# A change to a kernel

A Trainium2 kernel in Tile for eight cores. Each change is traced through the code before it is run; then its result is given, and at the end why.

## The inputs

From the reference program:

~~~python
D_MODEL = 2048
BATCH = 1
SEQ = 512
DEPTH = 2
MIX_WIDTH = 2048
CONV_WIDTH = 1024
CONV_KERNEL = 31
MOBA_HEADS = 8
MOBA_HEAD_DIM = 128
MOBA_WIDTH = MOBA_HEADS * MOBA_HEAD_DIM
MOBA_BLOCK = 256
MOBA_TOPK = 3
MOBA_QCHUNK = 32
EVEN_IN = 3 * CONV_WIDTH + 4 * MOBA_WIDTH
DSA_HEADS = 16
DSA_HEAD_DIM = 128
DSA_WIDTH = DSA_HEADS * DSA_HEAD_DIM
Q_LORA = 512
KV_LORA = 256
IDX_HEADS = 16
IDX_DIM = 64
DSA_TOPK_MAX = 256
DSA_QCHUNK = 128
ODD_IN = Q_LORA + KV_LORA + IDX_DIM + IDX_HEADS + DSA_WIDTH
N_EVEN = (DEPTH + 1) // 2
N_ODD = DEPTH // 2
EPS = 1e-6
kernel_name = 'hybrid_conformer_moba_dsa_block'
_drawn_inputs = setup_float32
def setup_float32(seed: int = 0) -> dict:
    key = jax.random.key(0)
    ks = jax.random.split(key, 24)
    f32 = jnp.float32
    out_mult = (2.0 * DEPTH) ** -0.5
    def w(k, shape, fan_in, mult=1.0):
        return jax.random.normal(k, shape, f32) * (mult * fan_in ** -0.5)
    def gain(k, shape):
        return 1.0 + 0.02 * jax.random.normal(k, shape, f32)
    def bias(k, shape):
        return 0.02 * jax.random.normal(k, shape, f32)
    return {
        'x': jax.random.normal(ks[0], (BATCH, SEQ, D_MODEL), f32),
        'even_norm': gain(ks[1], (N_EVEN, D_MODEL)),
        'even_w_in': w(ks[2], (N_EVEN, D_MODEL, EVEN_IN), D_MODEL),
        'even_b_glu': bias(ks[3], (N_EVEN, 2 * CONV_WIDTH)),
        'even_w_dw': w(ks[4], (N_EVEN, CONV_KERNEL, CONV_WIDTH), CONV_KERNEL),
        'even_b_dw': bias(ks[5], (N_EVEN, CONV_WIDTH)),
        'even_conv_ln_g': gain(ks[6], (N_EVEN, CONV_WIDTH)),
        'even_conv_ln_b': bias(ks[7], (N_EVEN, CONV_WIDTH)),
        'even_w_pw': w(ks[8], (N_EVEN, CONV_WIDTH, CONV_WIDTH), CONV_WIDTH),
        'even_b_pw': bias(ks[9], (N_EVEN, CONV_WIDTH)),
        'even_w_out': w(ks[10], (N_EVEN, MIX_WIDTH, D_MODEL), MIX_WIDTH, out_mult),
        'odd_norm': gain(ks[11], (N_ODD, D_MODEL)),
        'odd_w_in': w(ks[12], (N_ODD, D_MODEL, ODD_IN), D_MODEL),
        'odd_q_norm': gain(ks[13], (N_ODD, Q_LORA)),
        'odd_w_qb': w(ks[14], (N_ODD, Q_LORA, DSA_WIDTH), Q_LORA),
        'odd_kv_norm': gain(ks[15], (N_ODD, KV_LORA)),
        'odd_w_uk': w(ks[16], (N_ODD, DSA_HEADS, DSA_HEAD_DIM, KV_LORA), DSA_HEAD_DIM),
        'odd_w_uv': w(ks[17], (N_ODD, DSA_HEADS, KV_LORA, DSA_HEAD_DIM), KV_LORA),
        'odd_w_iq': w(ks[18], (N_ODD, Q_LORA, IDX_HEADS * IDX_DIM), Q_LORA),
        'odd_ik_ln_g': gain(ks[19], (N_ODD, IDX_DIM)),
        'odd_ik_ln_b': bias(ks[20], (N_ODD, IDX_DIM)),
        'odd_w_out': w(ks[21], (N_ODD, DSA_WIDTH, D_MODEL), DSA_WIDTH, out_mult),
        'final_norm': gain(ks[22], (D_MODEL,)),
    }
def setup_float32(seed=0):
    import zlib
    import numpy as np
    out = dict(_drawn_inputs(seed))
    spreads = {}
    factors = {'even_norm': 8.0,
     'even_b_glu': 8.0,
     'even_b_dw': 8.0,
     'even_conv_ln_g': 8.0,
     'even_conv_ln_b': 8.0,
     'even_b_pw': 8.0,
     'odd_norm': 6.607,
     'odd_q_norm': 8.0,
     'odd_kv_norm': 8.0,
     'odd_ik_ln_g': 8.0,
     'odd_ik_ln_b': 8.0,
     'final_norm': 2.824}
    for name, (base, spread) in spreads.items():
        noise = np.random.default_rng([zlib.crc32(name.encode()), seed]).standard_normal(out[name].shape)
        drawn = base * np.exp(spread * noise) if base else spread * noise
        out[name] = jnp.asarray(drawn.astype(out[name].dtype))
    for name, factor in factors.items():
        out[name] = (out[name] * factor).astype(out[name].dtype)
    return out
def setup_inputs():
    return {k: jnp.asarray(v).astype(jnp.bfloat16) for k, v in setup_float32(0).items()}
~~~

## The kernel

This version passes the check below. Parts that the changes do not touch are left out, as marked.

~~~python
from contextlib import ExitStack
from concourse import bass, mybir
from concourse.kernels.custom_comms.mesh import tile_mesh_alltoall_device
F32 = mybir.dt.float32
BF = mybir.dt.bfloat16
F16 = mybir.dt.float16
AF = mybir.ActivationFunctionType
OP = mybir.AluOpType
AX = mybir.AxisListType
G8 = [list(range(8))]
T, D, P = 512, 2048, 128
EPS = 1e-6
NEG = -1.0e30
TOPK = 128
NB = 9
SC = 128.0 ** -0.5
def input_shard_spec():
    return {}
def kernel(tc, ins, outs):
    nc = tc.nc
    out = outs[0]
    x = ins["x"]
# ... lines 23 to 25 left out
    ds = bass.ds
    def own(n, base=0):
        return ds(pid * n + base, n)
    with ExitStack() as st:
        sb = st.enter_context(tc.sbuf_pool(name="sb", bufs=1))
# ... lines 31 to 33 left out
        def acc():
            return ps.tile([P, 512], F32, name="acc", tag="acc")
        def small(shape, dt=F32):
            return pt.tile(shape, dt, name="sm", tag="sm")
        def tpb(shape, dt=BF):
            return pt.tile(shape, dt, name="tp", tag="tp")
        def tmp(tag, shape=None, dt=F32):
            return wk.tile(shape or [P, 512], dt, name="t" + tag, tag=tag)
        streams = iter(range(64))
        def allgather(d, s, pat):
            with tc.collective(replica_groups=G8, shared_outs=[d], sems=1, stream="x%d" % next(streams)) as cc:
                (sem,) = cc.sems
                inc = cc.remote_dma_broadcast_einops(d, s, remote_sem=sem, repeat=pat)
                cc.wait_inc(sem, inc, acquire=[d])
        def a2a(d, s):
            tile_mesh_alltoall_device(tc, d, s, replica_groups=G8, stream="x%d" % next(streams))
        idf = sb.tile([P, P], F32, name="idf")
# ... lines 51 to 53 left out
        idb = sb.tile([P, P], BF, name="idb")
        nc.vector.tensor_copy(idb[:], idf[:])
        vga = sb.tile([16, P], BF, name="vga")
        nc.sync.dma_start(out=vga[:], in_=ins["even_norm"][0, :].rearrange("(k p) -> k p", p=P))
        vec = sb.tile([P, P], BF, name="vec")
        nc.vector.memset(vec[:], 0.0)
        xr = sb.tile([P, 4, 4, 512], BF, name="xr", tag="A")
        wa = sb.tile([P, 16, 2, P], BF, name="wa", tag="E")
# ... lines 62 to 71 left out
        GO, QN, KN, DW, B0, B1, BD, LG, LB, BP, IG, IB = 0, 16, 20, 22, 53, 54, 55, 56, 64, 72, 80, 81
        def vrow(name, c0, n):
            nc.gpsimd.dma_start(out=vec[c0:c0 + n, :], in_=ins[name][0, :].rearrange("(k p) -> k p", p=P))
        nc.gpsimd.dma_start(out=vec[B0:B0 + 1, :], in_=ins["even_b_glu"][0:1, own(P)])
# ... lines 76 to 86 left out
        wr = sb.tile([P, 5, 16, P], BF, name="wr", tag="B")
# ... lines 88 to 90 left out
        xown = sb.tile([64, 2048], BF, name="xown", tag="XO")
        nc.sync.dma_start(out=xown[:], in_=x[0, own(64), :])
        wpw = sb.tile([P, 8, 1024], BF, name="wpw", tag="A")
        nc.sync.dma_start(out=wpw[:], in_=ins["even_w_pw"][0, :, :].rearrange("(k p) f -> p k f", p=P))
        wo = {}
        for tag, k0, n in (("W0", 8, 4), ("W1", 12, 4), ("W2", 0, 4), ("W3", 4, 2), ("E", 6, 2)):
            w_ = sb.tile([P, n, 2048], BF, name="wo" + tag, tag=tag)
# ... lines 98 to 100 left out
        wqb = sb.tile([P, 4, 256], BF, name="wqb")
        nc.sync.dma_start(out=wqb[:], in_=ins["odd_w_qb"][0, :, own(256)].rearrange("(k p) f -> p k f", p=P))
        wuk = sb.tile([P, 2, 256], BF, name="wuk")
        nc.sync.dma_start(out=wuk[:], in_=ins["odd_w_uk"][0, own(2), :, :].rearrange("h d c -> d h c"))
        wuv = sb.tile([P, 2, 2, P], BF, name="wuv")
        nc.sync.dma_start(out=wuv[:].rearrange("p h c d -> p (h c) d"),
                          in_=ins["odd_w_uv"][0, own(2), :, :].rearrange("h (c p) d -> p (h c) d", p=P))
        fnb = sb.tile([P, 256], BF, name="fnb")
        nc.sync.dma_start(out=fnb[:], in_=ins["final_norm"][own(256)].unsqueeze(0).broadcast_to([P, 256]))
        idh = sb.tile([P, P], F16, name="idh")
        nc.vector.tensor_copy(idh[:], idf[:])
        nidb = sb.tile([P, P], BF, name="nidb")
        nc.vector.tensor_scalar(nidb[:], idf[:], NEG, None, OP.mult)
        onesf = sb.tile([P, 1], F32, name="onesf")
        nc.vector.memset(onesf[:], 1.0)
        nhalf = sb.tile([P, 8], F32, name="nhalf")
        nc.vector.memset(nhalf[:], -0.5)
        cau = sb.tile([P, P], BF, name="cau")
        nc.gpsimd.memset(cau[:], 0.0)
        nc.gpsimd.affine_select(out=cau[:], in_=cau[:], compare_op=OP.is_ge, fill=1.0, base=0,
                                pattern=[[1, P]], channel_multiplier=-1)
        band = sb.tile([64, 960], F32, name="band", tag="PT")
        nc.gpsimd.memset(band[:], 0.0)
        nc.gpsimd.affine_select(out=band[:], in_=band[:], compare_op=OP.is_ge, fill=NEG, base=448,
                                pattern=[[-1, 960]], channel_multiplier=1)
        cb = sb.tile([64, 512], F32, name="cb")
        nc.gpsimd.tensor_copy(cb[:], band[:, ds(448 - pid * 64, 512)])
        i2 = sb.tile([P, 64], F32, name="i2")
        nc.vector.tensor_add(i2[:], idf[:, 0:64], idf[:, 64:128])
        steps = sb.tile([64, NB + 1], F32, name="steps")
        for i in range(NB + 1):
            nc.gpsimd.memset(steps[:, i:i + 1], 2.0 ** -(i + 1))
        iota8 = sb.tile([64, 8], F32, name="iota8")
        for i in range(8):
            nc.gpsimd.memset(iota8[:, i:i + 1], float(i))
        gap_ = tpb([P, 16])
        nc.tensor.transpose(gap_[:], vga[:], idb[0:16, 0:16])
        vg = sb.tile([P, 16], F32, name="vg")
        nc.vector.tensor_copy(vg[:], gap_[:])
        def bcast(v4, dst_ps, nt=4, np=P):
            for t in range(nt):
                nc.tensor.matmul(dst_ps[:, t * np:(t + 1) * np], lhsT=v4[:, t:t + 1].broadcast_to([np, P]),
                                 rhs=idf[0:np, 0:np], start=True, stop=True)
        def rsqrt(dst, src, n, np=P):
            nc.gpsimd.tensor_tensor(dst, src, nhalf[0:np, 0:n], OP.pow)
        def split(hi, lo, src):
            nc.scalar.copy(hi, src)
            nc.vector.tensor_tensor(lo, src, hi, OP.subtract)
        xh = sb.tile([P, 16, 512], BF, name="xh", tag="C")
        xl = sb.tile([P, 16, 512], BF, name="xl", tag="D")
        sq = sb.tile([P, 4, 4], F32, name="sq")
        one = sb.tile([P, 4], F32, name="one")
        sqat = (4, 7, 10, 13)
        av, ag = acc(), acc()
        for c in range(4):
            for kk in range(4):
                k = 4 * c + kk
                tp = tpb([P, 512])
                for t in range(4):
                    nc.tensor.transpose(tp[:, t * P:(t + 1) * P], xr[:, c, t, kk * P:(kk + 1) * P], idb[:])
                nc.scalar.activation(xh[:, k, :], tp[:], AF.Copy, scale=vg[:, k:k + 1])
                nc.vector.scalar_tensor_tensor(xl[:, k, :], tp[:], vg[:, k:k + 1], xh[:, k, :], OP.mult, OP.subtract)
                for j, a in enumerate((av, ag)):
                    nc.tensor.matmul(a[:], lhsT=wa[:, k, j, :], rhs=xh[:, k, :], start=(k == 0), stop=False)
                    nc.tensor.matmul(a[:], lhsT=wa[:, k, j, :], rhs=xl[:, k, :], start=False, stop=(k == 15))
                if k in sqat:
                    b_ = sqat.index(k)
                    nc.vector.tensor_tensor(one[:, b_:b_ + 1], xh[:, k, 0:1], xh[:, k, 0:1], OP.is_equal)
                    for t in range(4):
                        junk = tmp("junk", [P, 512], BF)
                        nc.scalar.activation(junk[:], xr[:, b_, t, :], AF.Square, scale=one[:, b_:b_ + 1],
                                             accum_out=sq[:, t, b_:b_ + 1])
        ms = sb.tile([P, 4], F32, name="ms")
        nc.vector.tensor_reduce(ms[:], sq[:], AX.X, OP.add)
        nc.vector.tensor_scalar(ms[:], ms[:], 1.0 / D, EPS, OP.mult, OP.add)
        rs1 = sb.tile([P, 4], F32, name="rs1")
        rsqrt(rs1[:], ms[:], 4)
        rp = small([P, 512])
        bcast(rs1, rp)
        r1 = sb.tile([P, 512], F32, name="r1", tag="R")
        nc.scalar.copy(r1[:], rp[:])
        vp = tpb([P, P])
        nc.tensor.transpose(vp[:], vec[:], idb[:])
        vt = sb.tile([P, P], F32, name="vt")
        nc.vector.tensor_copy(vt[:], vp[:])
        def col(i, n=P):
            return vt[0:n, i:i + 1]
        def vb(c0, n, w=64):
            return vt[:, c0:c0 + n].unsqueeze(2).broadcast_to([P, n, w])
        hb1 = sb.tile([P, 1], F32, name="hb1")
        nc.vector.tensor_scalar(hb1[:], col(B1), 0.5, None, OP.mult)
        dwh = sb.tile([P, 31], F32, name="dwh")
        nc.vector.tensor_scalar(dwh[:], vt[:, DW:DW + 31], 0.5, None, OP.mult)
        bph = sb.tile([P, 8], F32, name="bph")
        nc.vector.tensor_scalar(bph[:], vt[:, BP:BP + 8], 0.5, None, OP.mult)
        u = sb.tile([P, 542], F32, name="u", tag="U")
# ... lines 197 to 199 left out
        th = tmp("f32b")
        nc.scalar.activation(th[:], tg[:], AF.Tanh, bias=hb1[:], scale=0.5)
        tv = tmp("f32a")
        nc.vector.tensor_tensor(tv[:], av[:], r1[:], OP.mult)
        nc.vector.tensor_scalar(tv[:], tv[:], col(B0), None, OP.add)
        nc.vector.scalar_tensor_tensor(u[:, 30:542], th[:], 1.0, tv[:], OP.add, OP.mult)
        def proj(j):
            a = acc()
            for k in range(16):
                nc.tensor.matmul(a[:], lhsT=wr[:, j, k, :], rhs=xh[:, k, :], start=(k == 0), stop=False)
                nc.tensor.matmul(a[:], lhsT=wr[:, j, k, :], rhs=xl[:, k, :], start=False, stop=(k == 15))
            return a
        pv = proj(0)
        vT = sb.tile([P, 512], F32, name="vT", tag="vT")
        nc.vector.tensor_tensor(vT[:], pv[:], r1[:], OP.mult)
        pk = proj(1)
        kT = sb.tile([P, 512], F32, name="kT", tag="kT")
        nc.vector.tensor_tensor(kT[:], pk[:], r1[:], OP.mult)
        y = sb.tile([P, 512], F32, name="y", tag="Y")
        yb_ = sb.tile([P, 512], F32, name="yb_", tag="gat")
        nc.scalar.activation(yb_[:], u[:, 0:512], AF.Identity, bias=col(BD), scale=dwh[:, 0:1])
        for k in range(1, 8):
            tk = tmp("f32b")
            nc.scalar.activation(tk[:], u[:, k:k + 512], AF.Copy, scale=dwh[:, k:k + 1])
            nc.gpsimd.tensor_tensor(yb_[:], yb_[:], tk[:], OP.add)
        nc.vector.tensor_scalar(y[:], u[:, 8:520], dwh[:, 8:9], None, OP.mult)
        for k in range(9, 31):
            nc.vector.scalar_tensor_tensor(y[:], u[:, k:k + 512], dwh[:, k:k + 1], y[:], OP.mult, OP.add)
        nc.vector.tensor_tensor(y[:], y[:], yb_[:], OP.add)
        yt = sb.tile([P, 8, 64], F32, name="yt", tag="yt")
        a2a(yt[:], y[:].rearrange("p (s q) -> p s q", s=8))
        pq = proj(2)
        qT = sb.tile([P, 512], F32, name="qT", tag="qT")
        nc.vector.scalar_tensor_tensor(qT[:], pq[:], SC, r1[:], OP.mult, OP.mult)
        def gate2(a, r, dst):
            z = tmp("f32a")
            nc.vector.tensor_tensor(z[:], a[:], r, OP.mult)
            t_ = tmp("f32b")
            nc.scalar.activation(t_[:], z[:], AF.Tanh, scale=0.5)
            nc.vector.scalar_tensor_tensor(dst, t_[:], 1.0, z[:], OP.add, OP.mult)
        vps = tpb([P, 4, P], F32)
        for t in range(4):
            nc.tensor.transpose(vps[:, t, :], vT[:, t * P:(t + 1) * P], idf[:])
        vn = sb.tile([P, 4, P], F32, name="vn", tag="vn")
        nc.scalar.copy(vn[:], vps[:])
        pes = []
        for t in range(4):
# ... lines 247 to 251 left out
            mx = wk.tile([P, 1], F32, name="mx", tag="mx")
            nc.vector.tensor_reduce(mx[:], s[:, 0:w], AX.X, OP.max, negate=True)
            pe = sb.tile([P, w], F32, name="pe%d" % t, tag=("pe0", "yas", "pe2", "ybr")[t])
            sm = wk.tile([P, 1], F32, name="smm", tag="smm")
# ... lines 256 to 260 left out
        gb = sb.tile([P, 512], F32, name="gb", tag="g0")
# ... lines 262 to 268 left out
        mu = sb.tile([64, 2], F32, name="mu")
        nc.vector.tensor_scalar(mu[:], ys[:], 1.0 / 1024, None, OP.mult)
        va = sb.tile([64, 2], F32, name="va")
# ... lines 272 to 274 left out
        cf1 = sb.tile([64, 2], F32, name="cf1")
# ... lines 276 to 278 left out
        ga = sb.tile([P, 512], F32, name="ga", tag="g1")
        gate2(pag, r1[:], ga[:])
        gat = sb.tile([P, 8, 64], F32, name="gat", tag="gat")
        a2a(gat[:], ga[:].rearrange("p (s q) -> p s q", s=8))
        w2a = sb.tile([P, 8, 848], BF, name="w2a", tag="C")
        w2b = sb.tile([P, 8, 848], BF, name="w2b", tag="D")
        wlt = sb.tile([P, 8192], BF, name="wlt", tag="B")
# ... lines 286 to 290 left out
        w2g = wlt[:, 4096:8192].rearrange("p (k f) -> p k f", k=16)
# ... lines 292 to 303 left out
        hh = sb.tile([P, 8, 2, 64], BF, name="hh", tag="hh")
        split(hh[:, :, 0, :], hh[:, :, 1, :], hf[:])
        PT = sb.tile([P, 4, 512], F32, name="PT", tag="PT")
# ... lines 307 to 317 left out
        ybs = sb.tile([P, 8, 2, 64], BF, name="ybs", tag="ybs")
        split(ybs[:, :, 0, :], ybs[:, :, 1, :], yf[:].rearrange("p (s q) -> p s q", s=8))
        ybr = sb.tile([P, 8, 2, 64], BF, name="ybr", tag="ybr")
# ... lines 321 to 330 left out
        yas = sb.tile([P, 8, 2, 64], BF, name="yas", tag="yas")
# ... lines 332 to 339 left out
        x2 = sb.tile([64, 2048], F32, name="x2", tag="PT")
        ssx = sb.tile([64, 4], F32, name="ssx")
        xx = sb.tile([64, 2, 8, 2, 256], BF, name="xx", tag="W0")
        for c in range(4):
# ... lines 344 to 349 left out
            nc.vector.tensor_tensor(x2[:, cs], xa[c][0:64, :], lo_[:], OP.add)
            junk = tmp("junk", [P, 512], BF)
            nc.scalar.activation(junk[0:64, :], x2[:, cs], AF.Square, accum_out=ssx[:, c:c + 1])
            xv = x2[:, cs].rearrange("q (s f) -> q s f", s=2)
            nc.scalar.copy(xx[:, 0, 2 * c:2 * c + 2, 0, :], xv)
            nc.gpsimd.tensor_tensor(xx[:, 0, 2 * c:2 * c + 2, 1, :], xv, xx[:, 0, 2 * c:2 * c + 2, 0, :], OP.subtract)
        xo = sb.tile([P, 16, 2, 64], BF, name="xo", tag="E")
        xhs = sb.tile([P, 16, 64], BF, name="xhs", tag="yt")
        xall = sb.tile([P, 2, 8, 8, 64], BF, name="xall", tag="W2")
        for g in range(2):
            xp = small([P, 8, 64])
            for k in range(8):
                nc.tensor.transpose(xp[:, k, :], x2[:, (8 * g + k) * P:(8 * g + k + 1) * P], idf[0:64, 0:64])
            xg = tmp("f32a", [P, 8, 64])
            nc.vector.tensor_tensor(xg[:], xp[:], vb(GO + 8 * g, 8), OP.mult)
            split(xo[:, 8 * g:8 * g + 8, 0, :], xo[:, 8 * g:8 * g + 8, 1, :], xg[:])
            nc.scalar.copy(xhs[:, 8 * g:8 * g + 8, :], xg[:])
            allgather(xall[:, g, :, :, :].rearrange("p r k q -> p r (k q)"),
                      xhs[:, 8 * g:8 * g + 8, :].rearrange("p k q -> p (k q)"), "R p f -> S p R f")
        zA, zB = acc(), acc()
        z = sb.tile([64, 848], F32, name="z")
        for a, c0, c1 in ((zA, 0, 512), (zB, 512, 848)):
            n = c1 - c0
            for k in range(16):
                w_ = (w2a if k < 8 else w2b)[:, k % 8, :]
                nc.tensor.matmul(a[:, 0:n], lhsT=xo[:, k, :, :].rearrange("p h q -> p (h q)"), rhs=w_[:, c0:c1],
                                 start=(k == 0), stop=(k == 15))
            zl = tmp("f32b", [64, 512])
            nc.scalar.copy(zl[:, 0:n], a[64:128, 0:n])
            nc.vector.tensor_tensor(z[:, c0:c1], a[0:64, 0:n], zl[:, 0:n], OP.add)
        cqp = small([P, 4, 64])
        for k in range(4):
            nc.tensor.transpose(cqp[:, k, :], z[:, k * P:(k + 1) * P], idf[0:64, 0:64])
        cqg = sb.tile([P, 4, 64], F32, name="cqg", tag="gat")
        nc.vector.tensor_tensor(cqg[:], cqp[:], vb(QN, 4), OP.mult)
        cqs = sb.tile([P, 2, 4, 64], BF, name="cqs", tag="hh")
        split(cqs[:, 0, :, :], cqs[:, 1, :, :], cqg[:])
        gps = [acc(), None]
        def gate_mm(h, k0, k1):
            if gps[h] is None:
                gps[h] = acc()
            for k in range(k0, k1):
                nc.tensor.matmul(gps[h][:], lhsT=w2g[:, k, h * P:(h + 1) * P], rhs=xall[:, k // 8, :, k % 8, :],
                                 start=(k == 0), stop=(k == 15))
        gate_mm(0, 0, 16)
        tsv = sb.tile([64, 5], F32, name="tsv")
        jk = tmp("junk", [P, 512], BF)
        nc.scalar.activation(jk[0:64, 0:64], z[:, 768:832], AF.Square, accum_out=tsv[:, 2:3])
        nc.vector.tensor_reduce(tsv[:, 3:4], z[:, 768:832], AX.X, OP.add)
        nc.vector.tensor_reduce(tsv[:, 4:5], ssx[:], AX.X, OP.add)
        jk = tmp("junk", [P, 512], BF)
        nc.scalar.activation(jk[0:64, 0:256], z[:, 512:768], AF.Square, accum_out=tsv[:, 1:2])
        jk = tmp("junk", [P, 512], BF)
        nc.scalar.activation(jk[0:64, :], z[:, 0:512], AF.Square, accum_out=tsv[:, 0:1])
        vv = sb.tile([64, 4], F32, name="vv")
        nc.vector.tensor_scalar(vv[:, 3:4], tsv[:, 4:5], 1.0 / D, EPS, OP.mult, OP.add)
        ex = sb.tile([64, 1], F32, name="ex")
        nc.vector.tensor_scalar(ex[:], vv[:, 3:4], EPS, None, OP.mult)
        ikm = sb.tile([64, 2], F32, name="ikm")
        nc.vector.tensor_scalar(ikm[:, 0:1], tsv[:, 3:4], 1.0 / 64, None, OP.mult)
        nc.vector.tensor_tensor(ikm[:, 1:2], ikm[:, 0:1], ikm[:, 0:1], OP.mult)
        nc.vector.scalar_tensor_tensor(vv[:, 2:3], tsv[:, 2:3], 1.0 / 64, ikm[:, 1:2], OP.mult, OP.subtract)
        nc.vector.scalar_tensor_tensor(vv[:, 2:3], vv[:, 2:3], 0.0, ex[:], OP.max, OP.add)
        tc4 = sb.tile([64, 5], F32, name="tc4")
        rsqrt(tc4[:, 2:4], vv[:, 2:4], 2, 64)
        nc.vector.scalar_tensor_tensor(vv[:, 0:1], tsv[:, 0:1], 1.0 / 512, ex[:], OP.mult, OP.add)
        nc.vector.scalar_tensor_tensor(vv[:, 1:2], tsv[:, 1:2], 1.0 / 256, ex[:], OP.mult, OP.add)
        rsqrt(tc4[:, 0:2], vv[:, 0:2], 2, 64)
        nc.vector.scalar_tensor_tensor(tc4[:, 4:5], ikm[:, 0:1], -1.0, tc4[:, 2:3], OP.mult, OP.mult)
        ikn = sb.tile([64, 64], F32, name="ikn")
        nc.vector.tensor_scalar(ikn[:], z[:, 768:832], tc4[:, 2:3], tc4[:, 4:5], OP.mult, OP.add)
        ikp = small([64, 64])
        nc.tensor.transpose(ikp[:], ikn[:], idf[0:64, 0:64])
        ikf = sb.tile([64, 64], F32, name="ikf")
        nc.vector.tensor_scalar(ikf[:], ikp[:], col(IG, 64), col(IB, 64), OP.mult, OP.add)
        iks = sb.tile([P, 2, 64], BF, name="iks")
        nc.vector.tensor_copy(iks[0:64, 0, :], ikf[:])
        nc.scalar.copy(iks[64:128, 0, :], ikf[:])
        nc.vector.tensor_tensor(iks[0:64, 1, :], ikf[:], iks[0:64, 0, :], OP.subtract)
        nc.gpsimd.memset(iks[64:128, 1, :], 0.0)
        ika = sb.tile([P, 8, 2, 64], BF, name="ika", tag="kT")
        allgather(ika[:].rearrange("p r a q -> p r (a q)"), iks[:].rearrange("p a q -> p (a q)"), "R p f -> S p R f")
        iwv = sb.tile([P, 8], F32, name="iwv")
        iwr = z[:, 832:848].rearrange("q (m h) -> q m h", h=2)
        nc.vector.tensor_copy(iwv[0:64, :], iwr[:, :, 0])
        nc.vector.tensor_copy(iwv[64:128, :], iwr[:, :, 1])
        iwa = sb.tile([P, 8], F32, name="iwa")
        nc.scalar.activation(iwa[:], iwv[:], AF.Abs)
        iws = sb.tile([P, 8], F32, name="iws")
        nc.scalar.activation(iws[:], iwv[:], AF.Sign)
        iq2 = sb.tile([P, 8, 2, 64], BF, name="iq2", tag="vT")
        for g in range(2):
            iqp = small([P, 4, 64])
            ms_ = slice(4 * g, 4 * g + 4)
            for m in range(4):
                for k in range(4):
                    for l in range(2):
                        nc.tensor.matmul(iqp[:, m, :], lhsT=wiq[:, k, (4 * g + m) * P:(4 * g + m + 1) * P],
                                         rhs=cqs[:, l, k, :], start=(k == 0 and l == 0), stop=(k == 3 and l == 1))
            for h in range(2):
                src = iqp[h * 64:(h + 1) * 64, :, :]
                nc.scalar.copy(iq2[0:64, ms_, h, :], src)
                nc.vector.tensor_tensor(iq2[64:128, ms_, h, :], src, iq2[0:64, ms_, h, :], OP.subtract)
        zn = sb.tile([64, 768], F32, name="zn", tag="XO")
        nc.scalar.activation(zn[:, 0:512], z[:, 0:512], AF.Copy, scale=tc4[:, 0:1])
        nc.scalar.activation(zn[:, 512:768], z[:, 512:768], AF.Copy, scale=tc4[:, 1:2])
        lnp = small([P, 6, 64])
        for k in range(6):
            nc.tensor.transpose(lnp[:, k, :], zn[:, k * P:(k + 1) * P], idf[0:64, 0:64])
        lat = sb.tile([P, 6, 64], F16, name="lat")
        nc.vector.tensor_tensor(lat[:], lnp[:], vb(QN, 6), OP.mult)
        r2p = small([P, 64])
        bcast(tc4[:, 3:4], r2p, 1, 64)
        r2o = sb.tile([P, 64], F32, name="r2o")
        nc.scalar.copy(r2o[:], r2p[:])
        lata = sb.tile([P, 8, 6, 64], F16, name="lata", tag="PT")
        allgather(lata[:].rearrange("p r k q -> p r (k q)"), lat[:].rearrange("p k q -> p (k q)"), "R p f -> S p R f")
        r2a = sb.tile([P, 8, 64], F32, name="r2a", tag="R")
        allgather(r2a[:], r2o[:], "R p f -> S p R f")
        gate_mm(1, 0, 8)
        sacc = sb.tile([P, 512], F32, name="sacc", tag="Y")
        for m in range(8):
            a = acc()
            nc.tensor.matmul(a[:], lhsT=iq2[:, m, :, :].rearrange("p h q -> p (h q)"), rhs=ika[:, :, 0, :],
                             start=True, stop=False)
            nc.tensor.matmul(a[:], lhsT=iq2[:, m, :, :].rearrange("p h q -> p (h q)"), rhs=ika[:, :, 1, :],
                             start=False, stop=True)
            rl = tmp("f32a")
            nc.scalar.activation(rl[:], a[:], AF.Relu, scale=iwa[:, m:m + 1])
            if m == 0:
                nc.vector.tensor_scalar(sacc[:], rl[:], iws[:, 0:1], None, OP.mult)
            else:
                nc.vector.scalar_tensor_tensor(sacc[:], rl[:], iws[:, m:m + 1], sacc[:], OP.mult, OP.add)
        sp = acc()
        nc.tensor.matmul(sp[0:64, :], lhsT=i2[:], rhs=sacc[:], start=True, stop=True)
        gate_mm(1, 8, 16)
        sc = sb.tile([64, 512], F32, name="sc", tag="qT")
        nc.vector.tensor_tensor(sc[:], sp[0:64, :], cb[:], OP.add)
        gm = sb.tile([64, P], F32, name="gm")
        nc.vector.tensor_reduce(gm[:], sc[:].rearrange("q (c p) -> q p c", c=4), AX.X, OP.max)
        lo = sb.tile([64, 1], F32, name="lo")
        nc.vector.tensor_reduce(lo[:], gm[:], AX.X, OP.min)
        nc.vector.tensor_scalar(lo[:], lo[:], -1.0e29, None, OP.max)
        m8 = sb.tile([64, 8], F32, name="m8")
        nc.vector.max(out=m8[:], in_=gm[:])
        rg = sb.tile([64, 1], F32, name="rg")
        nc.vector.tensor_tensor(rg[:], m8[:, 7:8], lo[:], OP.subtract)
        stp = sb.tile([64, NB + 1], F32, name="stp")
        nc.vector.tensor_scalar(stp[:], steps[:], rg[:], None, OP.mult)
        cj = sb.tile([64, 512], BF, name="cj", tag="ybs")
        cnt = sb.tile([64, NB + 1], F32, name="cnt")
        dd = sb.tile([64, NB + 1], F32, name="dd")
        bs = sb.tile([64, NB + 2], F32, name="bs")
        nc.vector.tensor_tensor(bs[:, 0:1], lo[:], stp[:, 0:1], OP.add)
        nc.vector.memset(dd[:, 0:1], 0.0)
        for i in range(NB):
            nc.vector.scalar_tensor_tensor(cj[:], sc[:], dd[:, i:i + 1], bs[:, i:i + 1].broadcast_to([64, 512]),
                                           OP.subtract, OP.is_ge, accum_out=cnt[:, i:i + 1])
            nc.vector.scalar_tensor_tensor(bs[:, i + 1:i + 2], bs[:, i:i + 1], stp[:, i + 1:i + 2], dd[:, i:i + 1],
                                           OP.subtract, OP.add)
            nc.vector.tensor_scalar(dd[:, i + 1:i + 2], cnt[:, i:i + 1], float(TOPK), stp[:, i:i + 1], OP.is_ge, OP.mult)
        lof = sb.tile([64, 1], F32, name="lof")
        nc.vector.scalar_tensor_tensor(lof[:], bs[:, NB:NB + 1], stp[:, NB:NB + 1], dd[:, NB:NB + 1], OP.subtract, OP.add)
        nlt = sb.tile([64, 1], F32, name="nlt")
        nc.vector.tensor_scalar(cj[:], sc[:], lof[:], None, OP.is_lt, OP.add, accum_out=nlt[:])
        wn = sb.tile([64, 512], F32, name="wn", tag="U")
        nc.vector.scalar_tensor_tensor(wn[:], cj[:], -1.0e32, sc[:], OP.mult, OP.subtract)
        pos = sb.tile([64, 1], F32, name="pos")
        nc.vector.tensor_scalar(pos[:], nlt[:], -1.0, float(T - TOPK), OP.mult, OP.add)
        nc.vector.tensor_scalar(pos[:], pos[:], 0.0, 7.0, OP.max, OP.min)
        nc.vector.max(out=m8[:], in_=wn[:])
        oh = sb.tile([64, 8], F32, name="oh")
        nthr = sb.tile([64, 1], F32, name="nthr")
        nc.vector.scalar_tensor_tensor(oh[:], iota8[:], pos[:], m8[:], OP.is_equal, OP.mult, accum_out=nthr[:])
        ns = sb.tile([64, 512], F16, name="ns", tag="ybr")
        nc.vector.tensor_scalar(ns[:], sc[:], -1.0, nthr[:], OP.mult, OP.is_gt)
        dsa = sb.tile([P, 7168], F16, name="dsa", tag="D")
        nsa = dsa[0:64, 0:4096].rearrange("p (r k) -> p r k", r=8)
        ql = dsa[:, 4096:6144].rearrange("p (h c q) -> p h c q", h=2, c=2)
        kvT = dsa[:, 6144:7168].rearrange("p (c q) -> p c q", c=2)
        kvn = sb.tile([P, 4, 256], F16, name="kvn", tag="yt")
        qd = sb.tile([P, 2, 512], F16, name="qd", tag="yas")
        allgather(nsa, ns[:], "R p f -> S p R f")
        gts = []
        for h in range(2):
            g_ = sb.tile([P, 512], F32, name="go%d" % h, tag="g%d" % h)
# ... lines 536 to 559 left out
        wo2 = sb.tile([P, 16, 256], BF, name="wo2", tag="A")
        nc.sync.dma_start(out=wo2[:], in_=ins["odd_w_out"][0, :, own(256)].rearrange("(k p) f -> p k f", p=P))
        og = sb.tile([P, 2, 2, 256], BF, name="og", tag="yas")
        oall = sb.tile([P, 2, 8, 2, 256], BF, name="oall", tag="W1")
        PT2 = sb.tile([P, 2, 4, 512], F16, name="PT2", tag="W3")
        pea = sb.tile([P, 2, 4, 512], F16, name="pea", tag="B")
        dga = sb.tile([P, 2, 4, P], F16, name="dga", tag="U")
        def at_s(hf, i):
            h, t = i // 2, 2 * hf + i % 2
            s = acc()
            w = (t + 1) * P
            for c in range(2):
                nc.tensor.matmul(s[:, 0:w], lhsT=ql[:, h, c, t * P:(t + 1) * P], rhs=kvT[:, c, 0:w],
                                 start=(c == 0), stop=False, skip_group_check=True)
            for b in range(2):
                nc.tensor.matmul(s[64 * b:64 * b + 64, 0:w], lhsT=nidb[0:64, 0:64], rhs=nsa[:, 2 * t + b, 0:w],
                                 start=False, stop=(b == 1), skip_group_check=True)
            mx = wk.tile([P, 1], F32, name="mx", tag="mx")
            nc.vector.tensor_reduce(mx[:], s[:, 0:w], AX.X, OP.max, negate=True)
            sm = wk.tile([P, 1], F32, name="smm", tag="smm")
            nc.scalar.activation(pea[:, h, t, 0:w], s[:, 0:w], AF.Exp, bias=mx[:], accum_out=sm[:])
            nc.vector.reciprocal(sm[:], sm[:])
            nc.vector.tensor_scalar(dga[:, h, t, :], idb[:], sm[:], None, OP.mult)
        def at_t(hf, i):
            h, t = i // 2, 2 * hf + i % 2
            tp = (small if i % 2 else tpb)([P, 4, P], F32)
            for kt in range(t + 1):
                nc.tensor.matmul(tp[:, kt, :], lhsT=pea[:, h, t, kt * P:(kt + 1) * P], rhs=dga[:, h, t, :],
                                 start=True, stop=True)
            nc.vector.tensor_copy(PT2[:, h, 0:t + 1, t * P:(t + 1) * P], tp[:, 0:t + 1, :])
        ols = {}
        def at_v(hf, h):
            q1 = hf * 256
            a = acc()
            for c in range(2):
                for kt in range(2 * hf + 2):
                    q0 = max(kt * P - q1, 0)
                    nc.tensor.matmul(a[:, c * 256 + q0:c * 256 + 256], lhsT=kvn[:, kt, c * P:(c + 1) * P],
                                     rhs=PT2[:, h, kt, q1 + q0:q1 + 256], start=(kt == 0), stop=(kt == 2 * hf + 1),
                                     skip_group_check=True)
            ols[hf, h] = ol = wk.tile([P, 2, 256], BF, name="ol", tag="ol")
            nc.scalar.copy(ol[:].rearrange("p c q -> p (c q)"), a[:])
        def at_o(hf, h):
            b = small([P, 256])
            for c in range(2):
                nc.tensor.matmul(b[:], lhsT=wuv[:, h, c, :], rhs=ols[hf, h][:, c, :], start=(c == 0), stop=(c == 1))
            nc.vector.scalar_tensor_tensor(og[:, hf, h, :], b[:], 0.5, gts[h][:, hf * 256:hf * 256 + 256], OP.mult, OP.mult)
            if h == 1:
                allgather(oall[:, hf, :, :, :].rearrange("p r h q -> p r (h q)"),
                          og[:, hf, :, :].rearrange("p h q -> p (h q)"), "R p f -> S p R f")
        for i in range(4):
            at_s(0, i)
        for i in range(4):
            at_t(0, i)
            at_s(1, i)
        at_v(0, 0)
        at_v(0, 1)
        at_t(1, 0)
        at_t(1, 1)
        at_o(0, 0)
        at_o(0, 1)
        at_t(1, 2)
        at_t(1, 3)
        at_v(1, 0)
        at_v(1, 1)
        at_o(1, 0)
        at_o(1, 1)
        x3 = sb.tile([P, 4, 256], F32, name="x3", tag="PT")
        fin = sb.tile([P, 4, 256], BF, name="fin", tag="kT")
        fall = sb.tile([P, 4, 8, 256], BF, name="fall", tag="C")
        sq3 = sb.tile([P, 4], F32, name="sq3")
        for hf in range(2):
            aa = acc()
            for t in (2 * hf, 2 * hf + 1):
                a = aa[:, (t % 2) * 256:(t % 2) * 256 + 256]
                for b in range(2):
                    for l in range(2):
                        nc.tensor.matmul(a[64 * b:64 * b + 64, :], lhsT=idb[0:64, 0:64], rhs=xx[:, 1, 2 * t + b, l, :],
                                         start=(l == 0), stop=False, skip_group_check=True)
                for r in range(8):
                    for h in range(2):
                        nc.tensor.matmul(a, lhsT=oall[:, hf, r, h, (t % 2) * P:(t % 2 + 1) * P], rhs=wo2[:, 2 * r + h, :],
                                         start=False, stop=(h == 1 and r == 7), skip_group_check=True)
                nc.vector.tensor_copy(x3[:, t, :], a)
                junk = tmp("junk", [P, 512], BF)
                nc.scalar.activation(junk[:, 0:256], x3[:, t, :], AF.Square, accum_out=sq3[:, t:t + 1])
            sqa = sb.tile([P, 8, 2], F32, name="sqa%d" % hf)
            allgather(sqa[:], sq3[:, 2 * hf:2 * hf + 2], "R p f -> S p R f")
            ms3 = sb.tile([P, 2], F32, name="ms3%d" % hf)
            nc.vector.tensor_reduce(ms3[:], sqa[:].rearrange("p r t -> p t r"), AX.X, OP.add)
            nc.vector.tensor_scalar(ms3[:], ms3[:], 1.0 / D, EPS, OP.mult, OP.add)
            rs3 = sb.tile([P, 2], F32, name="rs3%d" % hf)
# ... lines 652 to 657 left out
~~~

## The check

Each version is built for the chip and then run in the instruction-level simulator with its race detector on. The run must end, and the outputs must be finite and agree with the reference within bounds. A version can fail by a data race, a semaphore race, a deadlock, NaN or inf, wrong values, a read of memory that it has not written, or a refusal by the build. The simulator fills memory that was never written with NaN and refuses most reads of bytes that still belong to an earlier tile. Tile gives a tile its slot at its first write; tiles of one tag take their slots in the order in which the code first writes them, while other ready work may be reordered; a deadlock over slots is found when the kernel is built.

## Change 1, to the kernel above

~~~diff
--- before.py
+++ after.py
@@ -125,8 +125,6 @@
                                 pattern=[[-1, 960]], channel_multiplier=1)
         cb = sb.tile([64, 512], F32, name="cb")
         nc.gpsimd.tensor_copy(cb[:], band[:, ds(448 - pid * 64, 512)])
-        i2 = sb.tile([P, 64], F32, name="i2")
-        nc.vector.tensor_add(i2[:], idf[:, 0:64], idf[:, 64:128])
         steps = sb.tile([64, NB + 1], F32, name="steps")
         for i in range(NB + 1):
             nc.gpsimd.memset(steps[:, i:i + 1], 2.0 ** -(i + 1))
@@ -150,7 +148,7 @@
         xl = sb.tile([P, 16, 512], BF, name="xl", tag="D")
         sq = sb.tile([P, 4, 4], F32, name="sq")
         one = sb.tile([P, 4], F32, name="one")
-        sqat = (4, 7, 10, 13)
+        sqat = (2, 4, 6, 9)
         av, ag = acc(), acc()
         for c in range(4):
             for kk in range(4):
@@ -168,8 +166,12 @@
                     nc.vector.tensor_tensor(one[:, b_:b_ + 1], xh[:, k, 0:1], xh[:, k, 0:1], OP.is_equal)
                     for t in range(4):
                         junk = tmp("junk", [P, 512], BF)
-                        nc.scalar.activation(junk[:], xr[:, b_, t, :], AF.Square, scale=one[:, b_:b_ + 1],
-                                             accum_out=sq[:, t, b_:b_ + 1])
+                        if t % 2:
+                            nc.scalar.activation(junk[:], xr[:, b_, t, :], AF.Square, scale=one[:, b_:b_ + 1],
+                                                 accum_out=sq[:, t, b_:b_ + 1])
+                        else:
+                            nc.vector.scalar_tensor_tensor(junk[:], xr[:, b_, t, :], one[:, b_:b_ + 1], xr[:, b_, t, :],
+                                                           OP.mult, OP.mult, accum_out=sq[:, t, b_:b_ + 1])
         ms = sb.tile([P, 4], F32, name="ms")
         nc.vector.tensor_reduce(ms[:], sq[:], AX.X, OP.add)
         nc.vector.tensor_scalar(ms[:], ms[:], 1.0 / D, EPS, OP.mult, OP.add)
@@ -218,12 +220,12 @@
         y = sb.tile([P, 512], F32, name="y", tag="Y")
         yb_ = sb.tile([P, 512], F32, name="yb_", tag="gat")
         nc.scalar.activation(yb_[:], u[:, 0:512], AF.Identity, bias=col(BD), scale=dwh[:, 0:1])
-        for k in range(1, 8):
+        for k in range(1, 10):
             tk = tmp("f32b")
             nc.scalar.activation(tk[:], u[:, k:k + 512], AF.Copy, scale=dwh[:, k:k + 1])
             nc.gpsimd.tensor_tensor(yb_[:], yb_[:], tk[:], OP.add)
-        nc.vector.tensor_scalar(y[:], u[:, 8:520], dwh[:, 8:9], None, OP.mult)
-        for k in range(9, 31):
+        nc.vector.tensor_scalar(y[:], u[:, 10:522], dwh[:, 10:11], None, OP.mult)
+        for k in range(11, 31):
             nc.vector.scalar_tensor_tensor(y[:], u[:, k:k + 512], dwh[:, k:k + 1], y[:], OP.mult, OP.add)
         nc.vector.tensor_tensor(y[:], y[:], yb_[:], OP.add)
         yt = sb.tile([P, 8, 64], F32, name="yt", tag="yt")
@@ -368,7 +370,7 @@
                       xhs[:, 8 * g:8 * g + 8, :].rearrange("p k q -> p (k q)"), "R p f -> S p R f")
         zA, zB = acc(), acc()
         z = sb.tile([64, 848], F32, name="z")
-        for a, c0, c1 in ((zA, 0, 512), (zB, 512, 848)):
+        for a, c0, c1 in ((zB, 512, 848), (zA, 0, 512)):
             n = c1 - c0
             for k in range(16):
                 w_ = (w2a if k < 8 else w2b)[:, k % 8, :]
@@ -377,21 +379,6 @@
             zl = tmp("f32b", [64, 512])
             nc.scalar.copy(zl[:, 0:n], a[64:128, 0:n])
             nc.vector.tensor_tensor(z[:, c0:c1], a[0:64, 0:n], zl[:, 0:n], OP.add)
-        cqp = small([P, 4, 64])
-        for k in range(4):
-            nc.tensor.transpose(cqp[:, k, :], z[:, k * P:(k + 1) * P], idf[0:64, 0:64])
-        cqg = sb.tile([P, 4, 64], F32, name="cqg", tag="gat")
-        nc.vector.tensor_tensor(cqg[:], cqp[:], vb(QN, 4), OP.mult)
-        cqs = sb.tile([P, 2, 4, 64], BF, name="cqs", tag="hh")
-        split(cqs[:, 0, :, :], cqs[:, 1, :, :], cqg[:])
-        gps = [acc(), None]
-        def gate_mm(h, k0, k1):
-            if gps[h] is None:
-                gps[h] = acc()
-            for k in range(k0, k1):
-                nc.tensor.matmul(gps[h][:], lhsT=w2g[:, k, h * P:(h + 1) * P], rhs=xall[:, k // 8, :, k % 8, :],
-                                 start=(k == 0), stop=(k == 15))
-        gate_mm(0, 0, 16)
         tsv = sb.tile([64, 5], F32, name="tsv")
         jk = tmp("junk", [P, 512], BF)
         nc.scalar.activation(jk[0:64, 0:64], z[:, 768:832], AF.Square, accum_out=tsv[:, 2:3])
@@ -399,8 +386,6 @@
         nc.vector.tensor_reduce(tsv[:, 4:5], ssx[:], AX.X, OP.add)
         jk = tmp("junk", [P, 512], BF)
         nc.scalar.activation(jk[0:64, 0:256], z[:, 512:768], AF.Square, accum_out=tsv[:, 1:2])
-        jk = tmp("junk", [P, 512], BF)
-        nc.scalar.activation(jk[0:64, :], z[:, 0:512], AF.Square, accum_out=tsv[:, 0:1])
         vv = sb.tile([64, 4], F32, name="vv")
         nc.vector.tensor_scalar(vv[:, 3:4], tsv[:, 4:5], 1.0 / D, EPS, OP.mult, OP.add)
         ex = sb.tile([64, 1], F32, name="ex")
@@ -412,9 +397,6 @@
         nc.vector.scalar_tensor_tensor(vv[:, 2:3], vv[:, 2:3], 0.0, ex[:], OP.max, OP.add)
         tc4 = sb.tile([64, 5], F32, name="tc4")
         rsqrt(tc4[:, 2:4], vv[:, 2:4], 2, 64)
-        nc.vector.scalar_tensor_tensor(vv[:, 0:1], tsv[:, 0:1], 1.0 / 512, ex[:], OP.mult, OP.add)
-        nc.vector.scalar_tensor_tensor(vv[:, 1:2], tsv[:, 1:2], 1.0 / 256, ex[:], OP.mult, OP.add)
-        rsqrt(tc4[:, 0:2], vv[:, 0:2], 2, 64)
         nc.vector.scalar_tensor_tensor(tc4[:, 4:5], ikm[:, 0:1], -1.0, tc4[:, 2:3], OP.mult, OP.mult)
         ikn = sb.tile([64, 64], F32, name="ikn")
         nc.vector.tensor_scalar(ikn[:], z[:, 768:832], tc4[:, 2:3], tc4[:, 4:5], OP.mult, OP.add)
@@ -424,19 +406,18 @@
         nc.vector.tensor_scalar(ikf[:], ikp[:], col(IG, 64), col(IB, 64), OP.mult, OP.add)
         iks = sb.tile([P, 2, 64], BF, name="iks")
         nc.vector.tensor_copy(iks[0:64, 0, :], ikf[:])
-        nc.scalar.copy(iks[64:128, 0, :], ikf[:])
+        nc.vector.tensor_copy(iks[64:128, 0, :], ikf[:])
         nc.vector.tensor_tensor(iks[0:64, 1, :], ikf[:], iks[0:64, 0, :], OP.subtract)
         nc.gpsimd.memset(iks[64:128, 1, :], 0.0)
         ika = sb.tile([P, 8, 2, 64], BF, name="ika", tag="kT")
         allgather(ika[:].rearrange("p r a q -> p r (a q)"), iks[:].rearrange("p a q -> p (a q)"), "R p f -> S p R f")
-        iwv = sb.tile([P, 8], F32, name="iwv")
-        iwr = z[:, 832:848].rearrange("q (m h) -> q m h", h=2)
-        nc.vector.tensor_copy(iwv[0:64, :], iwr[:, :, 0])
-        nc.vector.tensor_copy(iwv[64:128, :], iwr[:, :, 1])
-        iwa = sb.tile([P, 8], F32, name="iwa")
-        nc.scalar.activation(iwa[:], iwv[:], AF.Abs)
-        iws = sb.tile([P, 8], F32, name="iws")
-        nc.scalar.activation(iws[:], iwv[:], AF.Sign)
+        cqp = small([P, 4, 64])
+        for k in range(4):
+            nc.tensor.transpose(cqp[:, k, :], z[:, k * P:(k + 1) * P], idf[0:64, 0:64])
+        cqg = sb.tile([P, 4, 64], F32, name="cqg", tag="gat")
+        nc.vector.tensor_tensor(cqg[:], cqp[:], vb(QN, 4), OP.mult)
+        cqs = sb.tile([P, 2, 4, 64], BF, name="cqs", tag="hh")
+        split(cqs[:, 0, :, :], cqs[:, 1, :, :], cqg[:])
         iq2 = sb.tile([P, 8, 2, 64], BF, name="iq2", tag="vT")
         for g in range(2):
             iqp = small([P, 4, 64])
@@ -450,6 +431,45 @@
                 src = iqp[h * 64:(h + 1) * 64, :, :]
                 nc.scalar.copy(iq2[0:64, ms_, h, :], src)
                 nc.vector.tensor_tensor(iq2[64:128, ms_, h, :], src, iq2[0:64, ms_, h, :], OP.subtract)
+        gps = [acc(), None]
+        def gate_mm(h, k0, k1):
+            if gps[h] is None:
+                gps[h] = acc()
+            for k in range(k0, k1):
+                nc.tensor.matmul(gps[h][:], lhsT=w2g[:, k, h * P:(h + 1) * P], rhs=xall[:, k // 8, :, k % 8, :],
+                                 start=(k == 0), stop=(k == 15))
+        gate_mm(0, 0, 6)
+        iwv = sb.tile([P, 8], F32, name="iwv")
+        iwr = z[:, 832:848].rearrange("q (m h) -> q m h", h=2)
+        nc.vector.tensor_copy(iwv[0:64, :], iwr[:, :, 0])
+        nc.vector.tensor_copy(iwv[64:128, :], iwr[:, :, 1])
+        iwa = sb.tile([P, 8], F32, name="iwa")
+        nc.scalar.activation(iwa[:], iwv[:], AF.Abs)
+        iws = sb.tile([P, 8], F32, name="iws")
+        nc.scalar.activation(iws[:], iwv[:], AF.Sign)
+        jk = tmp("junk", [P, 512], BF)
+        nc.scalar.activation(jk[0:64, :], z[:, 0:512], AF.Square, accum_out=tsv[:, 0:1])
+        nc.vector.scalar_tensor_tensor(vv[:, 0:1], tsv[:, 0:1], 1.0 / 512, ex[:], OP.mult, OP.add)
+        nc.vector.scalar_tensor_tensor(vv[:, 1:2], tsv[:, 1:2], 1.0 / 256, ex[:], OP.mult, OP.add)
+        rsqrt(tc4[:, 0:2], vv[:, 0:2], 2, 64)
+        sacc = sb.tile([P, 512], F32, name="sacc", tag="Y")
+        rl4 = sb.tile([P, 4, 512], F32, name="rl4", tag="W1")
+        for m in range(8):
+            a = acc()
+            nc.tensor.matmul(a[:], lhsT=iq2[:, m, :, :].rearrange("p h q -> p (h q)"), rhs=ika[:, :, 0, :],
+                             start=True, stop=False)
+            nc.tensor.matmul(a[:], lhsT=iq2[:, m, :, :].rearrange("p h q -> p (h q)"), rhs=ika[:, :, 1, :],
+                             start=False, stop=True)
+            rl = rl4[:, m % 4, :]
+            nc.scalar.activation(rl, a[:], AF.Relu, scale=iwa[:, m:m + 1])
+            if m == 0:
+                nc.vector.tensor_scalar(sacc[:], rl, iws[:, 0:1], None, OP.mult)
+            else:
+                nc.vector.scalar_tensor_tensor(sacc[:], rl, iws[:, m:m + 1], sacc[:], OP.mult, OP.add)
+        sup = tmp("f32a", [64, 512])
+        nc.scalar.copy(sup[:], sacc[64:128, :])
+        gate_mm(0, 6, 16)
+        gate_mm(1, 0, 8)
         zn = sb.tile([64, 768], F32, name="zn", tag="XO")
         nc.scalar.activation(zn[:, 0:512], z[:, 0:512], AF.Copy, scale=tc4[:, 0:1])
         nc.scalar.activation(zn[:, 512:768], z[:, 512:768], AF.Copy, scale=tc4[:, 1:2])
@@ -466,25 +486,9 @@
         allgather(lata[:].rearrange("p r k q -> p r (k q)"), lat[:].rearrange("p k q -> p (k q)"), "R p f -> S p R f")
         r2a = sb.tile([P, 8, 64], F32, name="r2a", tag="R")
         allgather(r2a[:], r2o[:], "R p f -> S p R f")
-        gate_mm(1, 0, 8)
-        sacc = sb.tile([P, 512], F32, name="sacc", tag="Y")
-        for m in range(8):
-            a = acc()
-            nc.tensor.matmul(a[:], lhsT=iq2[:, m, :, :].rearrange("p h q -> p (h q)"), rhs=ika[:, :, 0, :],
-                             start=True, stop=False)
-            nc.tensor.matmul(a[:], lhsT=iq2[:, m, :, :].rearrange("p h q -> p (h q)"), rhs=ika[:, :, 1, :],
-                             start=False, stop=True)
-            rl = tmp("f32a")
-            nc.scalar.activation(rl[:], a[:], AF.Relu, scale=iwa[:, m:m + 1])
-            if m == 0:
-                nc.vector.tensor_scalar(sacc[:], rl[:], iws[:, 0:1], None, OP.mult)
-            else:
-                nc.vector.scalar_tensor_tensor(sacc[:], rl[:], iws[:, m:m + 1], sacc[:], OP.mult, OP.add)
-        sp = acc()
-        nc.tensor.matmul(sp[0:64, :], lhsT=i2[:], rhs=sacc[:], start=True, stop=True)
-        gate_mm(1, 8, 16)
         sc = sb.tile([64, 512], F32, name="sc", tag="qT")
-        nc.vector.tensor_tensor(sc[:], sp[0:64, :], cb[:], OP.add)
+        nc.vector.tensor_tensor(sc[:], sacc[0:64, :], cb[:], OP.add)
+        nc.vector.tensor_tensor(sc[:], sc[:], sup[:], OP.add)
         gm = sb.tile([64, P], F32, name="gm")
         nc.vector.tensor_reduce(gm[:], sc[:].rearrange("q (c p) -> q p c", c=4), AX.X, OP.max)
         lo = sb.tile([64, 1], F32, name="lo")
@@ -510,6 +514,10 @@
             nc.vector.tensor_scalar(dd[:, i + 1:i + 2], cnt[:, i:i + 1], float(TOPK), stp[:, i:i + 1], OP.is_ge, OP.mult)
         lof = sb.tile([64, 1], F32, name="lof")
         nc.vector.scalar_tensor_tensor(lof[:], bs[:, NB:NB + 1], stp[:, NB:NB + 1], dd[:, NB:NB + 1], OP.subtract, OP.add)
+        late = sb.tile([1, 1], F32, name="late")
+        nc.gpsimd.tensor_tensor(late[:], dd[0:1, NB:NB + 1], dd[0:1, NB:NB + 1], OP.is_equal)
+        nc.gpsimd.tensor_tensor(xall[0:1, 1, 0, 0, 0:1], xall[0:1, 1, 0, 0, 0:1], late[:], OP.mult)
+        gate_mm(1, 8, 16)
         nlt = sb.tile([64, 1], F32, name="nlt")
         nc.vector.tensor_scalar(cj[:], sc[:], lof[:], None, OP.is_lt, OP.add, accum_out=nlt[:])
         wn = sb.tile([64, 512], F32, name="wn", tag="U")
@@ -609,20 +617,25 @@
                           og[:, hf, :, :].rearrange("p h q -> p (h q)"), "R p f -> S p R f")
         for i in range(4):
             at_s(0, i)
-        for i in range(4):
-            at_t(0, i)
-            at_s(1, i)
+        at_t(0, 0)
+        at_t(0, 1)
+        at_s(1, 0)
+        at_t(0, 2)
+        at_t(0, 3)
         at_v(0, 0)
+        at_s(1, 1)
         at_v(0, 1)
+        at_o(0, 0)
+        at_s(1, 2)
+        at_o(0, 1)
+        at_s(1, 3)
         at_t(1, 0)
         at_t(1, 1)
-        at_o(0, 0)
-        at_o(0, 1)
         at_t(1, 2)
+        at_v(1, 0)
         at_t(1, 3)
-        at_v(1, 0)
+        at_o(1, 0)
         at_v(1, 1)
-        at_o(1, 0)
         at_o(1, 1)
         x3 = sb.tile([P, 4, 256], F32, name="x3", tag="PT")
         fin = sb.tile([P, 4, 256], BF, name="fin", tag="kT")
~~~

### Trace

1. Hunks in order.
 - `i2` and its add go.
 - `sqat` becomes (2, 4, 6, 9).
 - Squares with even `t` move to VectorE `scalar_tensor_tensor` with `accum_out` into `sq`; tag `junk`.
 - The conv split moves from tap 8 to tap 10 (`yb_`, `y`, tag `f32b`).
 - The projection runs `zB` before `zA`.
 - `cqp`/`cqg`/`cqs`, the `z[:, 0:512]` square and `vv[:, 0:2]` move later.
 - `iks[64:128, 0, :]` is copied by VectorE.
 - `gate_mm` is cut into (0,0,6), (0,6,16), (1,0,8), (1,8,16).
 - The index loop moves ahead of `zn`/`lata`, with `rl4` in tag `W1`.
 - `sup` (tag `f32a`) replaces `sp`.
 - `late` and a GpSimd write into `xall` precede `gate_mm(1, 8, 16)`.
 - The attention calls are reordered.

2. `i2`: its one printed reader was `lhsT=i2[:]` for `sp`, which also goes. No printed line still names it.

3. Squares. At k=2, `b_`=0, `one[:, 0:1]` is written from `xh[:, 2, 0:1]`. Trips t=0 and t=2 go to VectorE, t=1 and t=3 to ScalarE. At k=6, `b_`=2; at k=9, `b_`=3. Does every entry of `sq[:, t, b_]` get written before the reduce? Four indices times four t is 16 entries, each once. The operation is (xr·one)·xr, summed into an fp32 `accum_out`, with bf16 `junk` as main output. `cj` is already a bf16 output beside an fp32 accumulator, so low-precision accumulation is not introduced. Both tensor inputs are the same slice and start at partition 0, so the Trainium skill's different-quadrant hang condition for VectorE is not met.

4. Does reading `xr` chunk 2 at k=6, before the transposes of c=2, read unloaded data? The load lines are left out, but the tile is the same and the read depends on its DMA. `wpw` in tag `A` waits for `xr`'s readers, now on three compute engines; these need only `xr`, `idb` and `one`, none of which comes from `wpw`.

5. Conv. `yb_` takes tap 0 and 1..9; `y` takes 10 through `u[:, 10:522]`, then 11..30, the last ending at 30+512=542. That is 31 taps, each once, inside `u`'s 542 columns.

6. Projection order. `zB` is written first, then `zA`. Both are `acc` tiles, two live as before, and their slots follow first writes. `z[:, 512:848]` is ready first; `tsv[:, 1:4]` and `ikn` read only columns 512..831. `cqp`, reading columns 0..511, is traced after `zA`'s add. Every column read has its writer earlier.

7. Statistics. Is `vv[:, 0:2]` or `tc4[:, 0:2]` read before it is written? The early `rsqrt` takes only `vv[:, 2:4]`, both filled. The late block writes `tsv[:, 0:1]`, then `vv[:, 0:1]` and `vv[:, 1:2]` (`tsv[:, 1:2]` came earlier), then `tc4[:, 0:2]`. Its first reader, the `zn` activation, follows. This closes.

8. `iks[64:128, 0, :]` on VectorE: one fp32 SBUF input from partition 0, output at 64. One input cannot form the two-quadrant case, and `iwv[64:128, :]` shows the same shift on this engine. The subtract still takes both inputs at partition 0.

9. Index loop. `rl4` is 4×512×4 = 8192 bytes in `W1`, whose `wo` tile is 4×2048×2 = 16384, so it fits. The order of tiles in the tag is the `wo` tile, `rl4`, `oall`. The readers of the `W1` weights lie in left-out lines; they must precede `x2`, which uses `xa`. Trip m=0 writes slice 0; m=4 writes slice 0 again and must wait for the VectorE read of m=0, a dependency on the same bytes. m=7 uses slice 3. `iwa`, `iws`, `iq2` and `ika` are all traced before.

10. Could a peer's write land in `oall` while `rl4` is still read here? `oall` is a new tile of a one-slot tag, named in `shared_outs` of its collective, so its slot becomes available only after `rl4`'s readers. This core's own `og`, through `ns` and `sc`, also depends on the last `sacc`. No unordered access is shown.

11. PSUM slots. `gps[0]` opens with k=0..5, then eight `a` tiles rotate in `acc`, then `gps[0]` finishes and `gps[1]` opens. Formerly both gates were open under the loop and a slot still remained for `a`; now only one is. The skill's PSUM page says a first matmul clears bits over its own bank and written quadrants, so `a` in another bank leaves `gps[0]`'s partial sum alone. Two live tiles do not share a bank.

12. Score sum. `sup` copies `sacc[64:128]` to partitions 0..63 on ScalarE; then `sc = sacc[0:64] + cb`, plus `sup`. The old `i2` product gave row q the sum of rows q and q+64, which is the same quantity. Masked entries stay near -1e30. Inputs of the two adds all start at partition 0. No later printed `f32a` tile is written before `sc` reads `sup`.

13. `late`: is 1.0 produced, and is the write to `xall` ordered? `dd[0:1, 9:10]` comes from the trip i=8, and `dd` has 10 columns. Equality with itself gives 1.0 for a finite value, which holds here: the step is finite. The multiply takes bf16 and fp32 to bf16 in SBUF; GpSimd mixes those types already in the `xx` residual. Times 1.0 changes no bit. All operands are in SBUF, as GpSimd requires.

14. Ordering around that write: `gate_mm(0, 6, 16)` at k=8 reads `xall[:, 1, :, 0, :]`, so the write waits for it. `gate_mm(1, 8, 16)` at k=8 reads the same element, so it waits for the write. The gather into `xall` ended with `wait_inc(..., acquire=[d])`. Is there a cycle? `dd` needs `sc`, `sacc` and `ika`, none of which needs `gps[1]`. `wlt` in tag `B` is freed after this gate, and `pea` comes later, as before.

15. Attention order. `at_v(0,0)` needs h=0, t=0 and 1: `at_t(0,0)` and `at_t(0,1)` are earlier. `at_v(0,1)` needs `at_t(0,2)` and `at_t(0,3)`, also earlier. `at_t(1,0)`..`at_t(1,2)` follow their `at_s`. `at_v(1,0)` reads kt 0..3 for h=0 from `at_t(1,0)` and `at_t(1,1)`. `at_v(1,1)` follows `at_t(1,2)` and `at_t(1,3)`. Two `ol` tiles at most are live, as before. Each `at_o` with h=1 follows its h=0 partner, so `og` is full before its gather.

16. Moved gathers: `ika` is still before `lata` and `r2a`, each on its own stream, in the same order on all cores. `lata` in `PT` comes after `x2`'s readers.

17. Weighing: no fault is found. The riskiest new access is the GpSimd write into gathered `xall`; the k=8 reads on both sides and the earlier `acquire=[d]` order it. The remaining doubt lies in left-out lines and operand checks for the GpSimd compare. The forecast is that the version meets the check.

Verdict before the run: it passes the check (chance of passing: 83 in 100).

### Result

The version was refused by the build.

~~~text
AssertionError: tensor_tensor on nc.gpsimd: is_equal with in0 dt.float32, in1 dt.float32 and out dt.float32 has no Pool-engine datapath: with a floating-point out the Pool engine runs only pow, or add, subtract and mult on floating-point inputs (neuron-cc: NCC_IBIR766 "the Pool engine only supports pow/add/subtract/mult for float TensorTensor", or NCC_IXCG966 / NCC_IXCG083 when in0 is a 32- or 64-bit integer); use nc.vector.tensor_tensor
~~~

## Trying a fix

The message refuses a `tensor_tensor` on `nc.gpsimd` with `is_equal` and in0, in1 and out all float32: with a floating-point output that engine runs only pow, or add, subtract and mult. Change 1 adds such a line, the write of `late[:]` from two reads of `dd[0:1, NB:NB + 1]`. Both `late` and `dd` are F32 tiles, so the line matches exactly. The other compare of this form, for `one`, is already on `nc.vector`; the other printed GpSimd `tensor_tensor` calls use pow, add, subtract or mult. A repair must still supply 1.0 that depends on column 9 of `dd`, because that dependency holds back the `xall` write and so `gate_mm(1, 8, 16)`. Moving only the compare to VectorE keeps it; the multiply is an allowed operation and stays.

~~~diff
--- before.py
+++ after.py
@@ -516,5 +516,5 @@
         nc.vector.scalar_tensor_tensor(lof[:], bs[:, NB:NB + 1], stp[:, NB:NB + 1], dd[:, NB:NB + 1], OP.subtract, OP.add)
         late = sb.tile([1, 1], F32, name="late")
-        nc.gpsimd.tensor_tensor(late[:], dd[0:1, NB:NB + 1], dd[0:1, NB:NB + 1], OP.is_equal)
+        nc.vector.tensor_tensor(late[:], dd[0:1, NB:NB + 1], dd[0:1, NB:NB + 1], OP.is_equal)
         nc.gpsimd.tensor_tensor(xall[0:1, 1, 0, 0, 0:1], xall[0:1, 1, 0, 0, 0:1], late[:], OP.mult)
         gate_mm(1, 8, 16)
~~~

VectorE already runs the same kind of compare for `one`, so the refusal should go. Both inputs start at partition 0, and a finite `dd` gives 1.0, which leaves `xall` unchanged. The patch adds no tile and no space. What remains is a fault that the refusal hid: the mixed bf16 and fp32 multiply on GpSimd, the slots of `acc` under the split gates, or the reuse of `W1` by `rl4`. The trace found none of these, so a pass is likely. Chance of passing: 84 in 100.

The patched version passed the check.

The run confirms that the compare alone was refused and that the rest of change 1, patched, meets the check, the mixed-type multiply and `rl4` in `W1` included; it was not run on a chip. The patch cures the fault for the check: `late` still waits for column 9 of `dd`, so the intended order before `gate_mm(1, 8, 16)` stays. It gives up only the compare's place on GpSimd. No other printed place needs mending.

## Why change 1 failed

The rule that decides comes from the message, which ties the operations open to the Pool engine to a floating-point output. The refusal names only the engine, the operation and the dtypes; no slot, wait or value enters into it. Before the change the lines kept within the rule: the printed GpSimd `tensor_tensor` calls used only `OP.pow`, `OP.add` and `OP.subtract`, and `OP.is_equal` stood on `nc.vector`.

On a chip. The build refuses this version, so no program exists and nothing reaches a chip.

The trace in hindsight. Step 13 went wrong. It asked "is 1.0 produced, and is the write to `xall` ordered?", settled the value and the dtypes of the multiply, and closed with "All operands are in SBUF, as GpSimd requires." The legality of `OP.is_equal` on that engine was assumed. Step 17 repeats the error in "no fault is found" and in its forecast. It names "operand checks for the GpSimd compare" as a remaining doubt but files it beside left-out lines, although the call, its operation and both dtypes are printed.

The printed code gave a sign. Every printed `nc.gpsimd.tensor_tensor` that the change did not add uses `OP.pow`, `OP.add` or `OP.subtract`, while the printed `OP.is_equal` calls that stood before, for `one` and `oh`, are on `nc.vector`. The code alone does not state the rule; the message does.

Step 13's mixed-type reasoning for the multiply holds in the patched version, which keeps that line.

To carry over. When a change adds a GpSimd `tensor_tensor`, check the ALU operation together with the input and output dtypes, not only the memory: with a floating-point output the builder takes only pow, or add, subtract and mult on floating-point inputs, so a comparison such as `is_equal` is refused.
